# A change to a kernel

A Trainium2 kernel in Tile for eight cores. Each change is traced through the code before it is run; then its result is given, and at the end why.

## The inputs

From the reference program:

~~~python
D_MODEL = 1024
BATCH = 1
SEQ = 2048
DEPTH = 2
CHUNK = 64
PLE_DIM = 256
N_A = DEPTH // 2
N_B = DEPTH - N_A
POOL_WINDOWS = (2, 4, 8, 16)
N_POOL_GROUPS = len(POOL_WINDOWS)
POOL_GROUP_DIM = D_MODEL // N_POOL_GROUPS
POOL_WMAX = max(POOL_WINDOWS)
SB_HEADS = 16
SB_HEAD_DIM = D_MODEL // SB_HEADS
SB_SCALE = SB_HEAD_DIM ** -0.5
Q_BLOCK = 128
EPS = 1e-6
kernel_name = "yoco_pool_stickbreaking_hybrid"
_drawn_inputs = setup_float32
def setup_float32(seed: int = 0) -> dict:
    key = jax.random.key(0)
    ks = jax.random.split(key, 20)
    D, C = D_MODEL, POOL_GROUP_DIM
    f32 = jnp.float32
    def nrm(k, shape, fan_in, gain=1.0):
        return jax.random.normal(k, shape, f32) * (gain * fan_in ** -0.5)
    def gain(k, shape):
        return 1.0 + 0.05 * jax.random.normal(k, shape, f32)
    return {
        "x": jax.random.normal(ks[0], (BATCH, SEQ, D), f32),
        "p": jax.random.normal(ks[1], (DEPTH, BATCH, SEQ, PLE_DIM), f32),
        "a_norm": gain(ks[2], (N_A, D)),
        "a_w_in": nrm(ks[3], (N_A, D, 2 * D), D),
        "a_w_group": nrm(ks[4], (N_A, N_POOL_GROUPS, C, C), C),
        "a_scale": gain(ks[5], (N_A, D)),
        "a_w_out": nrm(ks[6], (N_A, D, D), D, 0.5),
        "kv_norm": gain(ks[7], (D,)),
        "w_kv": nrm(ks[8], (D, 2 * D), D),
        "k_norm": gain(ks[9], (SB_HEAD_DIM,)),
        "b_norm": gain(ks[10], (N_B, D)),
        "b_w_in": nrm(ks[11], (N_B, D, 2 * D), D),
        "b_q_norm": gain(ks[12], (N_B, SB_HEAD_DIM)),
        "b_w_out": nrm(ks[13], (N_B, D, D), D, 0.5),
        "ple_w": nrm(ks[14], (DEPTH, PLE_DIM, D), PLE_DIM, 0.5),
        "ple_gate_w": nrm(ks[15], (DEPTH, D, D), D),
    }
def setup_float32(seed=0):
    import zlib
    import numpy as np
    out = dict(_drawn_inputs(seed))
    spreads = {}
    factors = {'a_norm': 3.169,
     'a_scale': 4.426,
     'kv_norm': 6.002,
     'k_norm': 8.0,
     'b_norm': 5.954,
     'b_q_norm': 8.0}
    for name, (base, spread) in spreads.items():
        noise = np.random.default_rng([zlib.crc32(name.encode()), seed]).standard_normal(out[name].shape)
        drawn = base * np.exp(spread * noise) if base else spread * noise
        out[name] = __import__('jax').numpy.asarray(drawn.astype(out[name].dtype))
    for name, factor in factors.items():
        out[name] = (out[name] * factor).astype(out[name].dtype)
    return out
def setup_inputs():
    return {k: jnp.asarray(v).astype(jnp.bfloat16) for k, v in setup_float32(0).items()}
~~~

## The kernel

This version passes the check below.

~~~python
import numpy as np
import ml_dtypes
import concourse.bass as bass
import concourse.tile as tile
from concourse import mybir
from contextlib import ExitStack
F32 = mybir.dt.float32
BF16 = mybir.dt.bfloat16
F16 = mybir.dt.float16
I32 = mybir.dt.int32
ACT = mybir.ActivationFunctionType
ALU = mybir.AluOpType
AX = mybir.AxisListType
PSUM = bass.MemoryType.PSUM
D = 1024
KT = 8
EPS = 1e-6
NC = 8
GROUPS = [list(range(8))]
WINDOWS = (2, 4, 8, 16)
def input_shard_spec() -> dict[str, tuple]:
    return {}
def _band_tables():
    t = np.arange(128)[None, :]
    s = np.arange(128)[:, None]
    k = np.arange(16)[:, None]
    th = np.arange(16)[None, :]
    def one(first):
        main = np.zeros((128, 4, 128), np.float32)
        halo = np.zeros((32, 4, 16), np.float32)
        out = np.zeros((128, 704), np.float32)
        for g, w in enumerate(WINDOWS):
            cnt = np.minimum(t + 1, w) if first else np.full_like(t, w)
            main[:, g] = np.where((s <= t) & (s > t - w), 1.0 / cnt, 0.0) - (s == t)
            if not first:
                halo[16:, g] = np.where(k - 16 > th - w, 1.0 / w, 0.0)
        out[:, 0:512] = main.reshape(128, 512)
        out[:, 512:640] = np.eye(128)
        out[:32, 640:704] = halo.reshape(32, 64)
        return out
    return np.concatenate([one(c == 0) for c in range(NC)], axis=0)
def _const_table():
    ident = np.eye(128, dtype=np.float32)
    flip = ident[::-1].copy()
    p = np.arange(128)[:, None]
    c = np.arange(128)[None, :]
    mask = np.where(c <= p, -1e30, 0.0)
    bf = np.concatenate([ident, mask], axis=1).astype(ml_dtypes.bfloat16).view(np.uint16)
    hf = np.concatenate([ident, flip], axis=1).astype(np.float16).view(np.uint16)
    return np.concatenate([bf, hf], axis=1).view(ml_dtypes.bfloat16)
def kernel(tc: tile.TileContext, ins: dict, outs: list) -> None:
    nc = tc.nc
    out = outs[0]
    bands_d = nc.inline_tensor(_band_tables().astype(np.float16), name="bands")
    const_d = nc.inline_tensor(_const_table(), name="consts")
    pid = nc.sync.partition_id()
    outer, stage_a = ExitStack(), ExitStack()
    def pool(es, name, bufs, **kw):
        return es.enter_context(tc.tile_pool(name=name, bufs=bufs, **kw))
    cp = pool(outer, "const", 1)
    kp = pool(outer, "keep", 1)
    sp = pool(outer, "small", 2)
    b1p = pool(outer, "b1", 2)
    bk = pool(outer, "b1keep", 1)
    psB = pool(outer, "psB", 2, space=PSUM)
    wa = pool(stage_a, "wA", 1)
    aa = pool(stage_a, "actA", 1)
    psA = pool(stage_a, "psA", 3, space=PSUM)
    consts = cp.tile([128, 512], BF16, name="consts_sb")
    nc.scalar.dma_start(out=consts[:], in_=const_d[:, :])
    ident, mask = consts[:, 0:128], consts[:, 128:256]
    ident16, flip16 = consts[:, 256:384].bitcast(F16), consts[:, 384:512].bitcast(F16)
    band_sb = [cp.tile([128, 704], F16, name=f"band{h}") for h in range(2)]
    grow = cp.tile([32, 128], BF16, name="grow")
    hrow = cp.tile([2, 128], BF16, name="hrow")
    for n, src in enumerate([ins["a_norm"][0, :], ins["a_scale"][0, :], ins["b_norm"][0, :], ins["kv_norm"][:]]):
        nc.scalar.dma_start(out=grow[8 * n:8 * n + 8, :], in_=src.rearrange("(kt p) -> kt p", p=128))
    x_sb = [aa.tile([128, D], BF16, name=f"x{h}") for h in range(2)]
    xh_sb = [aa.tile([128, D], BF16, name=f"xo{h}", tag=f"sg{h}") for h in range(2)]
    warm = cp.tile([128, 1], F32, name="warm")
    nc.vector.memset(warm[:], 0.0)
    nc.scalar.activation(warm[:], warm[:], ACT.Sigmoid)
    for h in range(2):
        for q in range(1, 4):
            nc.gpsimd.memset(xh_sb[h][32 * q:32 * q + 32, :], 0.0)
    def load_x(h):
        nc.sync.dma_start(out=x_sb[h][:], in_=ins["x"][0, bass.ds(pid * 128 + 1024 * h, 128), :])
        prev = (pid + 15) % 16
        lo = prev * 128 + 96 if h == 0 else pid * 128 + 992
        nc.sync.dma_start(out=xh_sb[h][0:32, :], in_=ins["x"][0, bass.ds(lo, 32), :])
    def load_w(p_, src, cols, name, splits=1, after=None):
        w = p_.tile([128, src.shape[0] // 128, cols], BF16, tag=name, name=name)
        v = src.rearrange("(kt p) n -> p kt n", p=128)
        step = cols // splits
        for s in range(splits):
            ld = nc.sync.dma_start(out=w[:, :, s * step:(s + 1) * step], in_=v[:, :, s * step:(s + 1) * step])
            if after is not None:
                tc.add_manual_dep(ld.ins, after.ins.name,
                                  mybir.DependencyInfo(mybir.DependencyClass.Sync, mybir.DependencyReason.DATA),
                                  reason="load behind the exchange")
        return w
    load_x(0)
    nc.sync.dma_start(out=band_sb[0][:], in_=bands_d[bass.ds(pid * 128, 128), :])
    w_in = wa.tile([128, KT, 2048], BF16, name="w_in")
    w_in_v = ins["a_w_in"][0].rearrange("(kt p) n -> p kt n", p=128)
    for s in range(4):
        nc.sync.dma_start(out=w_in[:, :, s * 512:(s + 1) * 512], in_=w_in_v[:, :, s * 512:(s + 1) * 512])
        if s == 0:
            load_x(1)
            nc.sync.dma_start(out=band_sb[1][:], in_=bands_d[128:256, :])
    w_grp = wa.tile([128, 4, 2, 256], BF16, name="w_grp")
    nc.sync.dma_start(out=w_grp[:], in_=ins["a_w_group"][0].rearrange("g (ct p) d -> p g ct d", p=128))
    w_out = load_w(wa, ins["a_w_out"][0], D, "w_out", 2)
    p_sb = []
    for h in range(2):
        pt = aa.tile([128, 256], BF16, name=f"p0{h}")
        nc.sync.dma_start(out=pt[:], in_=ins["p"][0, 0, bass.ds(pid * 128 + 1024 * h, 128), :])
        p_sb.append(pt)
    for n, src in enumerate([ins["k_norm"].rearrange("(o h p) -> o h p", o=1, h=1),
                             ins["b_q_norm"].rearrange("o (h p) -> o h p", h=1)]):
        nc.sync.dma_start(out=hrow[n:n + 1, :].rearrange("o (h p) -> o h p", h=2), in_=src.to_broadcast([1, 2, 64]))
    ple0 = load_w(wa, ins["ple_w"][0], D, "ple0")
    gate0 = load_w(wa, ins["ple_gate_w"][0], D, "gate0", 2)
    w4r = bk.tile([128, KT, 512], BF16, name="w4r", tag="kv")
    w4 = kp.tile([128, KT, 512], F16, name="w4")
    for n, (src, off) in enumerate([
        (ins["b_w_in"][0], 0), (ins["w_kv"], 0), (ins["w_kv"], 1024), (ins["b_w_in"][0], 1024),
    ]):
        v = src.rearrange("(kt p) n -> p kt n", p=128)
        nc.sync.dma_start(out=w4r[:, :, n * 128:(n + 1) * 128], in_=v[:, :, bass.ds(pid * 128 + off, 128)])
    ple1 = load_w(kp, ins["ple_w"][1], D, "ple1")
    p1_sb = []
    for h in range(2):
        pt = kp.tile([128, 256], BF16, name=f"p1{h}")
        nc.sync.dma_start(out=pt[:], in_=ins["p"][1, 0, bass.ds(pid * 128 + 1024 * h, 128), :])
        p1_sb.append(pt)
    zeros = cp.tile([128, 1], F32, name="zeros")
    nc.gpsimd.memset(zeros[:], 0.0)
    gps0 = psA.tile([128, 1024], BF16, tag="d0", name="gT")
    nc.tensor.transpose(gps0[:, 0:32], grow[:], ident[0:32, 0:32])
    gains = cp.tile([128, 32], F32, name="gains")
    nc.vector.tensor_copy(gains[:], gps0[:, 0:32])
    a_norm, a_scale = gains[:, 0:8], gains[:, 8:16]
    def rsqrt(ss, n, inv, tag):
        v = sp.tile([128, n], F32, name="rs_v", tag=f"{tag}v")
        nc.vector.tensor_scalar(v[:], ss, inv, EPS, op0=ALU.mult, op1=ALU.add)
        y = sp.tile([128, n], I32, name="rs_y", tag=f"{tag}y")
        nc.vector.tensor_scalar(y[:], v[:].bitcast(I32), -0.5, float(0x5F3759DF), op0=ALU.mult, op1=ALU.add)
        yf = y[:].bitcast(F32)
        t = sp.tile([128, n], F32, name="rs_t", tag=f"{tag}t")
        for _ in range(2):
            nc.vector.scalar_tensor_tensor(t[:], yf, -0.5, v[:], op0=ALU.mult, op1=ALU.mult)
            nc.vector.tensor_tensor(t[:], t[:], yf, op=ALU.mult)
            nc.vector.scalar_tensor_tensor(yf, t[:], 1.5, yf, op0=ALU.add, op1=ALU.mult)
        return yf
    def transposes(src, perm, dst_ps, n=KT):
        for kt in range(n):
            nc.tensor.transpose(dst_ps[:, kt * 128:(kt + 1) * 128], src[:, kt * 128:(kt + 1) * 128], perm)
    class Stream:
        def __init__(self, act, ps, sfx):
            self.act, self.ps, self.sfx = act, ps, sfx
            self.n = 0
        def sb(self, shape, dtype, tag, name=None):
            self.n += 1
            return self.act.tile(shape, dtype, tag=f"{tag}{self.sfx}", name=f"{name or tag}{self.sfx}_{self.n}")
        def d(self, dtype=F32):
            self.n += 1
            return self.ps.tile([128, 512 if dtype == F32 else 1024], dtype, tag=f"d{self.sfx}",
                                name=f"d{self.sfx}_{self.n}")
    def gate_stage(S, xa, pt, ple, gate, res, ev=None, add=None):
        xab = S.sb([128, D], BF16, "xab")
        nc.scalar.copy(xab[:], xa[:])
        tps = S.d(BF16)
        transposes(xab, ident, tps)
        xaT = S.sb([128, KT, 128], BF16, "pooT")
        if ev is None:
            nc.vector.tensor_copy(xaT[:].rearrange("p a b -> p (a b)"), tps[:])
        else:
            nc.scalar.copy(xaT[:].rearrange("p a b -> p (a b)"), tps[:])
        pps = S.d(BF16)
        transposes(pt, ident, pps, 2)
        pT = S.sb([128, 2, 128], BF16, "pT")
        nc.scalar.copy(pT[:].rearrange("p a b -> p (a b)"), pps[:, 0:256])
        for n in range(2):
            sl = slice(n * 512, (n + 1) * 512)
            gps = S.d()
            for kt in range(KT):
                nc.tensor.matmul(gps[:], lhsT=xaT[:, kt, :], rhs=gate[:, kt, sl], start=kt == 0, stop=kt == KT - 1)
            sg = S.sb([128, 512], F32, "sg")
            nc.scalar.activation(sg[:], gps[:], ACT.Sigmoid)
            lps = S.d()
            for kt in range(2):
                nc.tensor.matmul(lps[:], lhsT=pT[:, kt, :], rhs=ple[:, kt, sl], start=kt == 0, stop=kt == 1)
            nc.vector.tensor_tensor(sg[:], lps[:], sg[:], op=ALU.mult)
            (add or nc.vector).tensor_tensor(res[:, sl], xa[:, sl], sg[:], op=ALU.add)
    def phase_a(h, S):
        stat = cp.tile([128, 2], F32, name=f"statA{h}")
        nc.vector.memset(stat[:], 1.0)
        junk = S.sb([128, D], BF16, "xab")
        junk2 = S.sb([128, D], BF16, "hn")
        nc.vector.tensor_tensor_reduce(junk[:], x_sb[h][:], x_sb[h][:], 1.0, 0.0, ALU.mult, ALU.add, stat[:, 0:1])
        nc.scalar.activation(junk2[0:32, :], xh_sb[h][0:32, :], ACT.Square, accum_out=stat[0:32, 1:2])
        rA = rsqrt(stat[:], 2, 1.0 / D, f"rA{h}")
        bs = S.sb([128, 704], F16, "xs")
        nc.vector.tensor_scalar(bs[:, 0:640], band_sb[h][:, 0:640], rA[:, 0:1], None, op0=ALU.mult)
        nc.vector.tensor_scalar(bs[:, 640:704], band_sb[h][:, 640:704], rA[:, 1:2], None, op0=ALU.mult)
        hpT = S.sb([128, KT, 512], F16, "hpT")
        for kt in range(KT):
            ps = S.d()
            nc.tensor.matmul(ps[:], lhsT=x_sb[h][:, kt * 128:(kt + 1) * 128], rhs=bs[:, 0:512],
                             start=True, stop=False, skip_group_check=True)
            nc.tensor.matmul(ps[:].rearrange("p (g t) -> p g t", g=4)[:, :, 0:16],
                             lhsT=xh_sb[h][:, kt * 128:(kt + 1) * 128],
                             rhs=bs[:, 640:704].rearrange("p (g t) -> p g t", g=4),
                             start=False, stop=True, skip_group_check=True)
            if kt % 2:
                nc.scalar.activation(hpT[:, kt, :], ps[:], ACT.Copy, scale=a_norm[:, kt:kt + 1])
            else:
                nc.vector.tensor_scalar(hpT[:, kt, :], ps[:], a_norm[:, kt:kt + 1], None, op0=ALU.mult)
        hT = S.sb([128, KT, 128], F16, "hT")
        for q in range(2):
            tps = S.d()
            for kt in range(4 * q, 4 * q + 4):
                nc.tensor.matmul(tps[:, (kt % 4) * 128:(kt % 4) * 128 + 128], lhsT=x_sb[h][:, kt * 128:(kt + 1) * 128],
                                 rhs=bs[:, 512:640], start=True, stop=True)
            nc.vector.tensor_tensor(hT[:, 4 * q:4 * q + 4, :], tps[:].rearrange("p (a b) -> p a b", a=4),
                                    a_norm[:, 4 * q:4 * q + 4].unsqueeze(2).to_broadcast([128, 4, 128]), op=ALU.mult)
        pooT = S.sb([128, KT, 128], F16, "pooT")
        for half in range(2):
            ps = S.d()
            for c in range(4):
                ct = half * 4 + c
                for kt in range(KT):
                    nc.tensor.matmul(ps[:, c * 128:(c + 1) * 128], lhsT=w_in[:, kt, ct * 128:(ct + 1) * 128],
                                     rhs=hpT[:, kt, (ct // 2) * 128:(ct // 2 + 1) * 128],
                                     start=kt == 0, stop=kt == KT - 1)
            nc.scalar.copy(pooT[:, half * 4:half * 4 + 4, :].rearrange("p a b -> p (a b)"), ps[:])
        zs = S.sb([128, KT, 128], F16, "zs")
        for half in range(2):
            ps = S.d()
            for c in range(4):
                ct = half * 4 + c
                for kt in range(KT):
                    nc.tensor.matmul(ps[:, c * 128:(c + 1) * 128],
                                     lhsT=w_in[:, kt, 1024 + ct * 128:1024 + (ct + 1) * 128],
                                     rhs=hT[:, kt, :], start=kt == 0, stop=kt == KT - 1)
            zsl = zs[:, half * 4:half * 4 + 4, :]
            nc.scalar.activation(zsl.rearrange("p a b -> p (a b)"), ps[:], ACT.Sigmoid)
            for c in range(4):
                ct = half * 4 + c
                nc.vector.scalar_tensor_tensor(zs[:, ct, :], ps[:, c * 128:(c + 1) * 128],
                                               a_scale[:, ct:ct + 1], zs[:, ct, :], op0=ALU.mult, op1=ALU.mult)
        yT = S.sb([128, KT, 128], F16, "hT")
        for half in range(2):
            ps = S.d()
            for c in range(4):
                dt_ = half * 4 + c
                g, dd = dt_ // 2, dt_ % 2
                for ct in range(2):
                    nc.tensor.matmul(ps[:, c * 128:(c + 1) * 128], lhsT=w_grp[:, g, ct, dd * 128:(dd + 1) * 128],
                                     rhs=pooT[:, 2 * g + ct, :], start=ct == 0, stop=ct == 1)
            nc.vector.tensor_tensor(yT[:, half * 4:half * 4 + 4, :].rearrange("p a b -> p (a b)"), ps[:],
                                    zs[:, half * 4:half * 4 + 4, :].rearrange("p a b -> p (a b)"), op=ALU.mult)
        xa = S.sb([128, D], F32, "xa")
        for n in range(2):
            ps = S.d()
            for kt in range(KT):
                nc.tensor.matmul(ps[:], lhsT=yT[:, kt, :], rhs=w_out[:, kt, n * 512:(n + 1) * 512],
                                 start=kt == 0, stop=kt == KT - 1)
            nc.vector.tensor_tensor(xa[:, n * 512:(n + 1) * 512], ps[:], x_sb[h][:, n * 512:(n + 1) * 512], op=ALU.add)
        x1 = kp.tile([128, D], F32, name=f"x1{h}")
        gate_stage(S, xa, p_sb[h], ple0, gate0, x1)
        return x1
    def phase_a_tail(h, S, x1):
        st = sp.tile([128, 1], F32, name=f"st{h}", tag=f"st{h}")
        junk = S.sb([128, D], BF16, "xab")
        nc.scalar.activation(junk[:], x1[:], ACT.Square, accum_out=st[:])
        r1 = rsqrt(st[:], 1, 1.0 / D, f"r1{h}")
        xn = S.sb([128, D], F16, "hn")
        nc.vector.tensor_scalar(xn[:], x1[:], r1[:, 0:1], None, op0=ALU.mult)
        tps = S.d(F16)
        transposes(xn, flip16, tps)
        xs = kp.tile([128, D], F16, name=f"xs{h}")
        nc.scalar.copy(xs[:], tps[:])
        return xs
    def exchange(dst, src, pattern, kind):
        with tc.collective(replica_groups=GROUPS, shared_outs=[dst], sems=1) as cc:
            (recv,) = cc.sems
            inc = cc.remote_dma_broadcast_einops(dst, src, remote_sem=recv, **{kind: pattern})
            cc.wait_inc(recv, inc, acquire=[dst], expected_ns=6500)
    for n in range(4):
        for kt in range(KT):
            gi = 16 if n in (0, 3) else 24
            nc.gpsimd.tensor_scalar(w4[:, kt, n * 128:(n + 1) * 128], w4r[:, kt, n * 128:(n + 1) * 128],
                                    gains[:, gi + kt:gi + kt + 1], 1.0, op0=ALU.mult, op1=ALU.mult)
    kv = bk.tile([128, 2, 16, 128], F16, name="kv", tag="kv")
    kT, vv = kv[:, 0], kv[:, 1]
    qp = bk.tile([128, 16, 2, 128], F16, name="qp")
    zz = bk.tile([128, 16, 128], F16, name="zz")
    qkn = [bk.tile([128, 2, 3, 128], F16, name=f"qkn{n}") for n in range(2)]
    for n in range(2):
        nc.gpsimd.memset(qkn[n][:], 0.0)
    xall = [kp.tile([128, 8, D], F16, name="xall0", tag="xall0"), None]
    x1s = [None, None]
    def rsqrt_ops(ss, n, inv, tag):
        v = sp.tile([128, n], F32, name="rs_v", tag=f"{tag}v")
        y = sp.tile([128, n], I32, name="rs_y", tag=f"{tag}y")
        t = sp.tile([128, n], F32, name="rs_t", tag=f"{tag}t")
        yf = y[:].bitcast(F32)
        ops = [
            lambda: nc.vector.tensor_scalar(v[:], ss, inv, EPS, op0=ALU.mult, op1=ALU.add),
            lambda: nc.vector.tensor_scalar(y[:], v[:].bitcast(I32), -0.5, float(0x5F3759DF), op0=ALU.mult, op1=ALU.add),
        ]
        for _ in range(2):
            ops += [
                lambda: nc.vector.scalar_tensor_tensor(t[:], yf, -0.5, v[:], op0=ALU.mult, op1=ALU.mult),
                lambda: nc.vector.tensor_tensor(t[:], t[:], yf, op=ALU.mult),
                lambda: nc.vector.scalar_tensor_tensor(yf, t[:], 1.5, yf, op0=ALU.add, op1=ALU.mult),
            ]
        return ops, yf
    class B1:
        def __init__(self, g):
            self.g = g
            self.raw = b1p.tile([128, 2, 256], F32, name=f"raw{g}", tag="raw")
            self.sq = b1p.tile([128, 2, 256], F32, name=f"sq{g}", tag="sq")
            self.ps, self.sgz = [None, None], [None, None]
        def mm(self, a, part):
            i = 2 * self.g + a
            if part == 0:
                self.ps[a] = psB.tile([128, 512], F32, tag="d", name=f"b{self.g}{a}")
            for kt in range(4 * part, 4 * part + 4):
                self.last = nc.tensor.matmul(self.ps[a][:], lhsT=xall[i // 8][:, i % 8, kt * 128:(kt + 1) * 128],
                                             rhs=w4[:, kt, :], start=kt == 0, stop=kt == KT - 1)
        def evac(self, a):
            ps, i = self.ps[a], 2 * self.g + a
            nc.scalar.copy(self.raw[:, a, :], ps[:, 0:256])
            nc.scalar.activation(self.sq[:, a, :], ps[:, 0:256], ACT.Square)
            nc.scalar.copy(vv[:, 15 - i, :], ps[:, 256:384])
            self.sgz[a] = b1p.tile([128, 128], F32, name=f"sgz{i}", tag="sgz")
            nc.scalar.activation(self.sgz[a][:], ps[:, 384:512], ACT.Sigmoid)
        def silu(self, a):
            nc.vector.tensor_tensor(zz[:, 15 - 2 * self.g - a, :], self.ps[a][:, 384:512], self.sgz[a][:], op=ALU.mult)
        def chain(self):
            ssum = sp.tile([128, 8], F32, name=f"ssum{self.g}", tag="ssum")
            ops, rr = rsqrt_ops(ssum[:], 8, 1.0 / 64, "rq")
            self.rr = rr.rearrange("p (a g) -> p a g", a=2)
            return [lambda: nc.vector.tensor_reduce(ssum[:], self.sq[:].rearrange("p a (g d) -> p (a g) d", d=64),
                                                    axis=AX.X, op=ALU.add)] + ops
        def norm(self, eng):
            qk = qkn[self.g % 2]
            for a in range(2):
                flat = qk[:, a].rearrange("p b c -> p (b c)")
                eng.tensor_tensor(
                    flat.rearrange("p (g d) -> p g d", d=64)[:, 0:4:3, :],
                    self.raw[:, a, 0:128].rearrange("p (g d) -> p g d", d=64),
                    self.rr[:, a, 0:2].unsqueeze(2).to_broadcast([128, 2, 64]), op=ALU.mult)
                eng.tensor_tensor(
                    qk[:, a, 2, :].rearrange("p (g d) -> p g d", d=64),
                    self.raw[:, a, 128:256].rearrange("p (g d) -> p g d", d=64),
                    self.rr[:, a, 2:4].unsqueeze(2).to_broadcast([128, 2, 64]), op=ALU.mult)
        def transpose(self):
            self.tps = psB.tile([128, 1024], F16, tag="d", name=f"bt{self.g}")
            for a in range(2):
                for w in range(3):
                    nc.tensor.transpose(self.tps[:, (a * 4 + w) * 128:(a * 4 + w + 1) * 128],
                                        qkn[self.g % 2][:, a, w, :], ident16)
        def place(self):
            t4 = self.tps[:].rearrange("p (a w t) -> p a w t", a=2, w=4)
            for a in range(2):
                slot = 15 - 2 * self.g - a
                nc.scalar.copy(qp[:, slot], t4[:, a, 0:2, :])
                self.placed = nc.scalar.activation(kT[:, slot, :], t4[:, a, 2, :], ACT.Copy, scale=gqk[:])
        def project_now(self):
            for a in range(2):
                self.mm(a, 0)
                self.mm(a, 1)
                self.evac(a)
                self.silu(a)
            for op in self.chain():
                op()
            self.norm(nc.vector)
    S0, S1 = Stream(aa, psA, "0"), Stream(aa, psA, "1")
    x1s[0] = phase_a(0, S0)
    xs0 = phase_a_tail(0, S0, x1s[0])
    hps = psB.tile([128, 1024], BF16, tag="d", name="hT_")
    nc.tensor.transpose(hps[:, 0:2], hrow[:], ident[0:2, 0:2])
    hg = cp.tile([128, 2], F32, name="hg")
    nc.vector.tensor_copy(hg[:], hps[:, 0:2])
    gqk = cp.tile([128, 1], F32, name="gqk")
    nc.vector.tensor_tensor(gqk[:], hg[:, 0:1], hg[:, 1:2], op=ALU.mult)
    exchange(xall[0][:], xs0[:], "R p f -> S p R f", "repeat")
    x1s[1] = phase_a(1, S1)
    b1s = [B1(0)]
    b1s[0].project_now()
    with tc.issue_after(b1s[0].last.ins):
        xs1 = phase_a_tail(1, S1, x1s[1])
    stage_a.close()
    rt = dict(reuse_waits="tile")
    bp = pool(outer, "B", 1, **rt)
    pP = pool(outer, "attP", 4, **rt)
    pa = pool(outer, "att", 4, **rt)
    fp = pool(outer, "fin", 1, **rt)
    psT = pool(outer, "psT", 2, space=PSUM, **rt)
    psO = pool(outer, "psO", 1, space=PSUM, **rt)
    psL = pool(outer, "psL", 3, space=PSUM, **rt)
    xall[1] = bp.tile([128, 8, D], F16, name="xall1", tag="xall1")
    exchange(xall[1][:], xs1[:], "R p f -> S p R f", "repeat")
    ysends = [bp.tile([128, 8, 128], F16, name=f"ys{h}") for h in range(2)]
    yrecvs = [bp.tile([128, 8, 128], F16, name=f"yr{h}") for h in range(2)]
    def final(h):
        S = Stream(fp, psB, "")
        xb = S.sb([128, D], F32, "xa")
        for n in range(2):
            ps = S.d()
            for kt in range(KT):
                nc.tensor.matmul(ps[:], lhsT=yrecvs[h][:, kt, :], rhs=b_out[:, kt, n * 512:(n + 1) * 512],
                                 start=kt == 0, stop=kt == KT - 1)
            nc.vector.tensor_tensor(xb[:, n * 512:(n + 1) * 512], ps[:], x1s[h][:, n * 512:(n + 1) * 512], op=ALU.add)
        res = S.sb([128, D], BF16, f"res{h}")
        gate_stage(S, xb, p1_sb[h], ple1, gate1, res, *((nc.scalar, nc.gpsimd) if h == 0 else ()))
        every = (kp, bp)[h].tile([128, 8, D], BF16, name=f"every{h}", tag=f"xall{h}")
        exchange(every[:], res[:], "R p f -> S p R f", "repeat")
        nc.sync.dma_start(out=out[0, h * 1024:(h + 1) * 1024, :].rearrange("(r p) f -> p r f", p=128), in_=every[:])
    def split(n, most):
        k = -(-n // most)
        return [n // k + (1 if x < n % k else 0) for x in range(k)]
    class Tile16:
        def __init__(self, i):
            self.i, self.slot, self.nblk = i, 15 - i, i + 1
            self.P, self.ops, self.first = [None, None], None, None
            self.a, self.aT, self.tps = {}, {}, {}
        def logits(self, hd, b0, nb):
            if b0 == 0:
                self.P[hd] = pP.tile([128, 2049], F32, name=f"P{self.i}{hd}", tag="P")
                nc.gpsimd.memset(self.P[hd][:, 0:1], 1.0)
            w, sl = nb * 128, self.slot + b0
            l = psL.tile([128, 512], F32, tag="l", name="l")
            nc.tensor.matmul(l[:, 0:w], lhsT=qp[:, self.slot, hd, :],
                             rhs=kT[:, sl:sl + nb, :].rearrange("p a b -> p (a b)"),
                             start=True, stop=b0 > 0, skip_group_check=True)
            if b0 == 0:
                nc.tensor.matmul(l[:, 0:128], lhsT=ident, rhs=mask, start=False, stop=True, skip_group_check=True)
            nc.scalar.activation(l[:, 0:w], l[:, 0:w], ACT.Sigmoid, scale=-0.125)
            return l
        def scan(self, hd, b0, nb, l):
            w, p0, P = nb * 128, b0 * 128, self.P[hd]
            nc.vector.tensor_tensor_scan(P[:, p0 + 1:p0 + w + 1], l[:, 0:w], zeros[:].to_broadcast([128, w]),
                                         1.0 if b0 == 0 else P[:, p0:p0 + 1], op0=ALU.mult, op1=ALU.add)
        def sub(self, hd, done, n):
            W, c0, P = n * 128, done * 128, self.P[hd]
            a = pa.tile([128, 1024], F16, name=f"a{self.i}{hd}{done}", tag="a")
            nc.gpsimd.tensor_tensor(a[:, 0:W], P[:, c0:c0 + W], P[:, c0 + 1:c0 + W + 1], op=ALU.subtract)
            self.a[hd, done] = a
        def flip(self, hd, done, n):
            tps = psT.tile([128, 1024], F16, tag="t", name="t")
            a = self.a[hd, done]
            for b in range(n):
                nc.tensor.transpose(tps[:, b * 128:(b + 1) * 128], a[:, b * 128:(b + 1) * 128], ident16)
            aT = pa.tile([128, 1024], F16, name=f"aT{self.i}{hd}{done}", tag="aT")
            nc.scalar.copy(aT[:, 0:n * 128], tps[:, 0:n * 128])
            self.aT[hd, done] = aT
        def pv(self, hd, done, n):
            if self.ops is None:
                self.ops = psO.tile([128, 128], F32, tag="o", name=f"o{self.i}")
            aT = self.aT[hd, done]
            for b in range(n):
                mm = nc.tensor.matmul(self.ops[:, hd * 64:hd * 64 + 64], lhsT=aT[:, b * 128:(b + 1) * 128],
                                      rhs=vv[:, self.slot + done + b, hd * 64:hd * 64 + 64],
                                      start=self.first is None, stop=done + b == self.nblk - 1, skip_group_check=True)
                if self.first is None:
                    self.first = mm
                elif done + b == 0:
                    tc.add_manual_dep(mm.ins, self.first.ins.name,
                                      mybir.DependencyInfo(mybir.DependencyClass.NoSync, mybir.DependencyReason.DATA),
                                      reason="the first matmul clears the bank's written bits")
        def gate(self):
            self.yrow = pa.tile([128, 128], F16, name=f"yrow{self.i}", tag="yrow")
            nc.vector.tensor_tensor(self.yrow[:], self.ops[:], zz[:, self.slot, :], op=ALU.mult)
        def turn(self):
            self.ty = psT.tile([128, 1024], F16, tag="t", name="ty")
            nc.tensor.transpose(self.ty[:, 0:128], self.yrow[:], flip16)
        def send(self):
            nc.vector.tensor_copy(ysends[self.i // 8][:, self.i % 8, :], self.ty[:, 0:128])
    pieces, start_of = [], {}
    for i in range(16):
        start_of[i] = len(pieces)
        tile_i, done = Tile16(i), 0
        for n in split(i + 1, 8):
            b0 = done
            parts = split(n, 4)
            for x, nb in enumerate(parts):
                for hd in range(2):
                    pieces.append((tile_i, hd, b0, nb, (done, n) if x == len(parts) - 1 else None))
                b0 += nb
            done += n
    N = len(pieces)
    at = {}
    def later(k, fn, *args):
        at.setdefault(k, []).append((fn, args))
    def place_b1(g, steps, chain0, per, t_step):
        box = []
        def quarter(x):
            if x == 0:
                box.append(B1(g))
                b1s.append(box[0])
            box[0].mm(x // 2, x % 2)
        for x, k in enumerate(steps):
            later(k, quarter, x)
            if x % 2:
                later(k + 1, lambda a: box[0].evac(a), x // 2)
                later(k + 2, lambda a: box[0].silu(a), x // 2)
        ops = []
        later(chain0, lambda: ops.extend(box[0].chain()))
        k = chain0
        for x in range(9):
            later(k, lambda x: ops[x](), x)
            if x % per == per - 1:
                k += 1
        later(k + 1, lambda: box[0].norm(nc.gpsimd))
        later(t_step, lambda: box[0].transpose())
        later(t_step + 1, lambda: box[0].place())
    for g in range(1, 3):
        b1s.append(B1(g))
        b1s[g].project_now()
        b1s[g - 1].transpose()
        b1s[g - 1].place()
    b_out = load_w(bp, ins["b_w_out"][0], D, "b_out", after=b1s[1].placed)
    gate1 = load_w(bp, ins["ple_gate_w"][1], D, "gate1", after=b1s[1].placed)
    later(3, lambda: b1s[2].transpose())
    later(4, lambda: b1s[2].place())
    place_b1(3, [0, 1, 2, 4], 6, 3, 12)
    place_b1(4, [5, 6, 7, 8], 11, 2, 20)
    place_b1(5, [10, 12, 14, 16], 19, 1, 32)
    place_b1(6, [20, 22, 24, 26], 29, 1, 42)
    place_b1(7, [30, 33, 36, 39], 42, 1, 56)
    later(start_of[8] + 9, lambda: exchange(yrecvs[0][:], ysends[0][:], "R p S f -> S p R f", "rearrange"))
    with tc.manual_schedule(engines={mybir.EngineType.PE, mybir.EngineType.Activation, mybir.EngineType.DVE,
                                     mybir.EngineType.Pool}):
        ls = {}
        for k in range(-2, N + 12):
            if k + 2 < N:
                t, hd, b0, nb, _ = pieces[k + 2]
                ls[k + 2] = t.logits(hd, b0, nb)
            if 0 <= k < N:
                t, hd, b0, nb, end = pieces[k]
                t.scan(hd, b0, nb, ls.pop(k))
                if end is not None:
                    t.sub(hd, *end)
                    later(k + 3 + hd, t.flip, hd, *end)
                    later(k + 4 + hd, t.pv, hd, *end)
                    if hd == 1 and sum(end) == t.nblk:
                        later(k + 6, t.gate)
                        later(k + 7, t.turn)
                        later(k + 8, t.send)
            for fn, args in at.pop(k, []):
                fn(*args)
        assert not at, at
    final(0)
    exchange(yrecvs[1][:], ysends[1][:], "R p S f -> S p R f", "rearrange")
    final(1)
    outer.close()
~~~

## The check

Each version is built for the chip and then run in the instruction-level simulator with its race detector on. The run must end, and the outputs must be finite and agree with the reference within bounds. A version can fail by a data race, a semaphore race, a deadlock, NaN or inf, wrong values, a read of memory that it has not written, or a refusal by the build. The simulator fills memory that was never written with NaN and refuses most reads of bytes that still belong to an earlier tile. Tile gives a tile its slot at its first write; tiles of one tag take their slots in the order in which the code first writes them, while other ready work may be reordered; a deadlock over slots is found when the kernel is built.

## Change 1, to the kernel above

~~~diff
--- before.py
+++ after.py
@@ -46,7 +46,11 @@
     c = np.arange(128)[None, :]
     mask = np.where(c <= p, -1e30, 0.0)
     bf = np.concatenate([ident, mask], axis=1).astype(ml_dtypes.bfloat16).view(np.uint16)
-    hf = np.concatenate([ident, flip], axis=1).astype(np.float16).view(np.uint16)
+    step = np.where(p == c + 1, 1.0, 0.0) - ident
+    edge = np.zeros((128, 256), np.float32)
+    edge[0, 0:128] = 1.0
+    edge[0, 255] = 1.0
+    hf = np.concatenate([ident, flip, step, edge], axis=1).astype(np.float16).view(np.uint16)
     return np.concatenate([bf, hf], axis=1).view(ml_dtypes.bfloat16)
 def kernel(tc: tile.TileContext, ins: dict, outs: list) -> None:
     nc = tc.nc
@@ -66,10 +70,12 @@
     wa = pool(stage_a, "wA", 1)
     aa = pool(stage_a, "actA", 1)
     psA = pool(stage_a, "psA", 3, space=PSUM)
-    consts = cp.tile([128, 512], BF16, name="consts_sb")
+    consts = cp.tile([128, 896], BF16, name="consts_sb")
     nc.scalar.dma_start(out=consts[:], in_=const_d[:, :])
     ident, mask = consts[:, 0:128], consts[:, 128:256]
     ident16, flip16 = consts[:, 256:384].bitcast(F16), consts[:, 384:512].bitcast(F16)
+    step16, ones16, edge16 = (consts[:, 512:640].bitcast(F16), consts[0:1, 640:768].bitcast(F16),
+                              consts[0:1, 768:896].bitcast(F16))
     band_sb = [cp.tile([128, 704], F16, name=f"band{h}") for h in range(2)]
     grow = cp.tile([32, 128], BF16, name="grow")
     hrow = cp.tile([2, 128], BF16, name="hrow")
@@ -293,36 +299,45 @@
             gi = 16 if n in (0, 3) else 24
             nc.gpsimd.tensor_scalar(w4[:, kt, n * 128:(n + 1) * 128], w4r[:, kt, n * 128:(n + 1) * 128],
                                     gains[:, gi + kt:gi + kt + 1], 1.0, op0=ALU.mult, op1=ALU.mult)
-    kv = bk.tile([128, 2, 16, 128], F16, name="kv", tag="kv")
-    kT, vv = kv[:, 0], kv[:, 1]
+    kvz = bk.tile([128, 3, 16, 128], F16, name="kv", tag="kv")
+    kT, vv, zz = kvz[:, 0], kvz[:, 1], kvz[:, 2]
     qp = bk.tile([128, 16, 2, 128], F16, name="qp")
-    zz = bk.tile([128, 16, 128], F16, name="zz")
     qkn = [bk.tile([128, 2, 3, 128], F16, name=f"qkn{n}") for n in range(2)]
     for n in range(2):
         nc.gpsimd.memset(qkn[n][:], 0.0)
     xall = [kp.tile([128, 8, D], F16, name="xall0", tag="xall0"), None]
     x1s = [None, None]
-    def rsqrt_ops(ss, n, inv, tag):
+    def rsqrt_ops(eng, ss, n, inv, tag):
         v = sp.tile([128, n], F32, name="rs_v", tag=f"{tag}v")
         y = sp.tile([128, n], I32, name="rs_y", tag=f"{tag}y")
         t = sp.tile([128, n], F32, name="rs_t", tag=f"{tag}t")
         yf = y[:].bitcast(F32)
         ops = [
-            lambda: nc.vector.tensor_scalar(v[:], ss, inv, EPS, op0=ALU.mult, op1=ALU.add),
-            lambda: nc.vector.tensor_scalar(y[:], v[:].bitcast(I32), -0.5, float(0x5F3759DF), op0=ALU.mult, op1=ALU.add),
+            lambda: eng.tensor_scalar(v[:], ss, inv, EPS, op0=ALU.mult, op1=ALU.add),
+            lambda: eng.tensor_scalar(y[:], v[:].bitcast(I32), -0.5, float(0x5F3759DF), op0=ALU.mult, op1=ALU.add),
         ]
+        if eng is nc.gpsimd:
+            ops.append(lambda: eng.tensor_scalar(v[:], v[:], -0.5, None, op0=ALU.mult))
         for _ in range(2):
-            ops += [
-                lambda: nc.vector.scalar_tensor_tensor(t[:], yf, -0.5, v[:], op0=ALU.mult, op1=ALU.mult),
-                lambda: nc.vector.tensor_tensor(t[:], t[:], yf, op=ALU.mult),
-                lambda: nc.vector.scalar_tensor_tensor(yf, t[:], 1.5, yf, op0=ALU.add, op1=ALU.mult),
-            ]
+            if eng is nc.gpsimd:
+                ops += [
+                    lambda: eng.tensor_tensor(t[:], yf, yf, op=ALU.mult),
+                    lambda: eng.tensor_tensor(t[:], t[:], v[:], op=ALU.mult),
+                    lambda: eng.tensor_scalar(t[:], t[:], 1.5, None, op0=ALU.add),
+                    lambda: eng.tensor_tensor(yf, t[:], yf, op=ALU.mult),
+                ]
+            else:
+                ops += [
+                    lambda: eng.scalar_tensor_tensor(t[:], yf, -0.5, v[:], op0=ALU.mult, op1=ALU.mult),
+                    lambda: eng.tensor_tensor(t[:], t[:], yf, op=ALU.mult),
+                    lambda: eng.scalar_tensor_tensor(yf, t[:], 1.5, yf, op0=ALU.add, op1=ALU.mult),
+                ]
         return ops, yf
     class B1:
         def __init__(self, g):
             self.g = g
             self.raw = b1p.tile([128, 2, 256], F32, name=f"raw{g}", tag="raw")
-            self.sq = b1p.tile([128, 2, 256], F32, name=f"sq{g}", tag="sq")
+            self.sq = b1p.tile([128, 2, 256], F32, name=f"sq{g}", tag="sq", bufs=1)
             self.ps, self.sgz = [None, None], [None, None]
         def mm(self, a, part):
             i = 2 * self.g + a
@@ -331,18 +346,22 @@
             for kt in range(4 * part, 4 * part + 4):
                 self.last = nc.tensor.matmul(self.ps[a][:], lhsT=xall[i // 8][:, i % 8, kt * 128:(kt + 1) * 128],
                                              rhs=w4[:, kt, :], start=kt == 0, stop=kt == KT - 1)
-        def evac(self, a):
-            ps, i = self.ps[a], 2 * self.g + a
+        def evac(self, a, eng):
+            ps, slot = self.ps[a], 15 - 2 * self.g - a
             nc.scalar.copy(self.raw[:, a, :], ps[:, 0:256])
-            nc.scalar.activation(self.sq[:, a, :], ps[:, 0:256], ACT.Square)
-            nc.scalar.copy(vv[:, 15 - i, :], ps[:, 256:384])
-            self.sgz[a] = b1p.tile([128, 128], F32, name=f"sgz{i}", tag="sgz")
+            if eng is nc.vector:
+                nc.scalar.activation(self.sq[:, a, :], ps[:, 0:256], ACT.Square)
+            nc.scalar.copy(kvz[:, 1:3, slot, :], ps[:, 256:512].rearrange("p (b c) -> p b c", b=2))
+            self.sgz[a] = b1p.tile([128, 128], F32, name=f"sgz{self.g}{a}", tag="sgz")
             nc.scalar.activation(self.sgz[a][:], ps[:, 384:512], ACT.Sigmoid)
-        def silu(self, a):
-            nc.vector.tensor_tensor(zz[:, 15 - 2 * self.g - a, :], self.ps[a][:, 384:512], self.sgz[a][:], op=ALU.mult)
-        def chain(self):
+        def spread(self, a, eng):
+            slot, raw = 15 - 2 * self.g - a, self.raw[:, a, :]
+            if eng is not nc.vector:
+                eng.tensor_tensor(self.sq[:, a, :], raw, raw, op=ALU.mult)
+            eng.tensor_tensor(zz[:, slot, :], zz[:, slot, :], self.sgz[a][:], op=ALU.mult)
+        def chain(self, eng):
             ssum = sp.tile([128, 8], F32, name=f"ssum{self.g}", tag="ssum")
-            ops, rr = rsqrt_ops(ssum[:], 8, 1.0 / 64, "rq")
+            ops, rr = rsqrt_ops(eng, ssum[:], 8, 1.0 / 64, "rq")
             self.rr = rr.rearrange("p (a g) -> p a g", a=2)
             return [lambda: nc.vector.tensor_reduce(ssum[:], self.sq[:].rearrange("p a (g d) -> p (a g) d", d=64),
                                                     axis=AX.X, op=ALU.add)] + ops
@@ -364,6 +383,18 @@
                 for w in range(3):
                     nc.tensor.transpose(self.tps[:, (a * 4 + w) * 128:(a * 4 + w + 1) * 128],
                                         qkn[self.g % 2][:, a, w, :], ident16)
+        def diff(self):
+            self.dps = psT.tile([128, 512], F32, tag="t", name=f"dv{self.g}")
+            for a in range(2):
+                slot, o = 15 - 2 * self.g - a, self.dps[:, (1 - a) * 128:(2 - a) * 128]
+                nc.tensor.matmul(o, lhsT=step16, rhs=vv[:, slot, :], start=a == 0, stop=slot == 15,
+                                 skip_group_check=True)
+                if slot < 15:
+                    nc.tensor.matmul(o, lhsT=edge16, rhs=vv[0:1, slot + 1, :], start=False, stop=True,
+                                     skip_group_check=True)
+        def keep_diff(self):
+            lo = 14 - 2 * self.g
+            nc.scalar.copy(dv[:, lo:lo + 2, :].rearrange("p a b -> p (a b)"), self.dps[:, 0:256])
         def place(self):
             t4 = self.tps[:].rearrange("p (a w t) -> p a w t", a=2, w=4)
             for a in range(2):
@@ -374,9 +405,9 @@
             for a in range(2):
                 self.mm(a, 0)
                 self.mm(a, 1)
-                self.evac(a)
-                self.silu(a)
-            for op in self.chain():
+                self.evac(a, nc.vector)
+                self.spread(a, nc.vector)
+            for op in self.chain(nc.vector):
                 op()
             self.norm(nc.vector)
     S0, S1 = Stream(aa, psA, "0"), Stream(aa, psA, "1")
@@ -397,7 +428,7 @@
     stage_a.close()
     rt = dict(reuse_waits="tile")
     bp = pool(outer, "B", 1, **rt)
-    pP = pool(outer, "attP", 4, **rt)
+    pP = pool(outer, "attP", 6, **rt)
     pa = pool(outer, "att", 4, **rt)
     fp = pool(outer, "fin", 1, **rt)
     psT = pool(outer, "psT", 2, space=PSUM, **rt)
@@ -405,6 +436,7 @@
     psL = pool(outer, "psL", 3, space=PSUM, **rt)
     xall[1] = bp.tile([128, 8, D], F16, name="xall1", tag="xall1")
     exchange(xall[1][:], xs1[:], "R p f -> S p R f", "repeat")
+    dv = bp.tile([128, 16, 128], F16, name="dv")
     ysends = [bp.tile([128, 8, 128], F16, name=f"ys{h}") for h in range(2)]
     yrecvs = [bp.tile([128, 8, 128], F16, name=f"yr{h}") for h in range(2)]
     def final(h):
@@ -427,12 +459,11 @@
     class Tile16:
         def __init__(self, i):
             self.i, self.slot, self.nblk = i, 15 - i, i + 1
-            self.P, self.ops, self.first = [None, None], None, None
-            self.a, self.aT, self.tps = {}, {}, {}
+            self.P, self.ops = [None, None], None
+            self.aT = {}
         def logits(self, hd, b0, nb):
             if b0 == 0:
-                self.P[hd] = pP.tile([128, 2049], F32, name=f"P{self.i}{hd}", tag="P")
-                nc.gpsimd.memset(self.P[hd][:, 0:1], 1.0)
+                self.P[hd] = pP.tile([128, 2048], F16, name=f"P{self.i}{hd}", tag="P")
             w, sl = nb * 128, self.slot + b0
             l = psL.tile([128, 512], F32, tag="l", name="l")
             nc.tensor.matmul(l[:, 0:w], lhsT=qp[:, self.slot, hd, :],
@@ -444,35 +475,26 @@
             return l
         def scan(self, hd, b0, nb, l):
             w, p0, P = nb * 128, b0 * 128, self.P[hd]
-            nc.vector.tensor_tensor_scan(P[:, p0 + 1:p0 + w + 1], l[:, 0:w], zeros[:].to_broadcast([128, w]),
-                                         1.0 if b0 == 0 else P[:, p0:p0 + 1], op0=ALU.mult, op1=ALU.add)
-        def sub(self, hd, done, n):
-            W, c0, P = n * 128, done * 128, self.P[hd]
-            a = pa.tile([128, 1024], F16, name=f"a{self.i}{hd}{done}", tag="a")
-            nc.gpsimd.tensor_tensor(a[:, 0:W], P[:, c0:c0 + W], P[:, c0 + 1:c0 + W + 1], op=ALU.subtract)
-            self.a[hd, done] = a
+            nc.vector.tensor_tensor_scan(P[:, p0:p0 + w], l[:, 0:w], zeros[:].to_broadcast([128, w]),
+                                         1.0 if b0 == 0 else P[:, p0 - 1:p0], op0=ALU.mult, op1=ALU.add)
         def flip(self, hd, done, n):
             tps = psT.tile([128, 1024], F16, tag="t", name="t")
-            a = self.a[hd, done]
+            P, c0 = self.P[hd], done * 128
             for b in range(n):
-                nc.tensor.transpose(tps[:, b * 128:(b + 1) * 128], a[:, b * 128:(b + 1) * 128], ident16)
+                nc.tensor.transpose(tps[:, b * 128:(b + 1) * 128], P[:, c0 + b * 128:c0 + (b + 1) * 128], ident16)
             aT = pa.tile([128, 1024], F16, name=f"aT{self.i}{hd}{done}", tag="aT")
             nc.scalar.copy(aT[:, 0:n * 128], tps[:, 0:n * 128])
             self.aT[hd, done] = aT
         def pv(self, hd, done, n):
             if self.ops is None:
                 self.ops = psO.tile([128, 128], F32, tag="o", name=f"o{self.i}")
+                nc.tensor.matmul(self.ops[:], lhsT=ones16, rhs=vv[0:1, self.slot, :], start=True, stop=False,
+                                 skip_group_check=True)
             aT = self.aT[hd, done]
             for b in range(n):
-                mm = nc.tensor.matmul(self.ops[:, hd * 64:hd * 64 + 64], lhsT=aT[:, b * 128:(b + 1) * 128],
-                                      rhs=vv[:, self.slot + done + b, hd * 64:hd * 64 + 64],
-                                      start=self.first is None, stop=done + b == self.nblk - 1, skip_group_check=True)
-                if self.first is None:
-                    self.first = mm
-                elif done + b == 0:
-                    tc.add_manual_dep(mm.ins, self.first.ins.name,
-                                      mybir.DependencyInfo(mybir.DependencyClass.NoSync, mybir.DependencyReason.DATA),
-                                      reason="the first matmul clears the bank's written bits")
+                nc.tensor.matmul(self.ops[:, hd * 64:hd * 64 + 64], lhsT=aT[:, b * 128:(b + 1) * 128],
+                                 rhs=dv[:, self.slot + done + b, hd * 64:hd * 64 + 64],
+                                 start=False, stop=done + b == self.nblk - 1, skip_group_check=True)
         def gate(self):
             self.yrow = pa.tile([128, 128], F16, name=f"yrow{self.i}", tag="yrow")
             nc.vector.tensor_tensor(self.yrow[:], self.ops[:], zz[:, self.slot, :], op=ALU.mult)
@@ -480,25 +502,23 @@
             self.ty = psT.tile([128, 1024], F16, tag="t", name="ty")
             nc.tensor.transpose(self.ty[:, 0:128], self.yrow[:], flip16)
         def send(self):
-            nc.vector.tensor_copy(ysends[self.i // 8][:, self.i % 8, :], self.ty[:, 0:128])
+            nc.scalar.copy(ysends[self.i // 8][:, self.i % 8, :], self.ty[:, 0:128])
     pieces, start_of = [], {}
     for i in range(16):
         start_of[i] = len(pieces)
-        tile_i, done = Tile16(i), 0
-        for n in split(i + 1, 8):
-            b0 = done
-            parts = split(n, 4)
-            for x, nb in enumerate(parts):
-                for hd in range(2):
-                    pieces.append((tile_i, hd, b0, nb, (done, n) if x == len(parts) - 1 else None))
-                b0 += nb
-            done += n
+        tile_i, parts, done, b0 = Tile16(i), split(i + 1, 4), 0, 0
+        for x, nb in enumerate(parts):
+            b0 += nb
+            end = (done, b0 - done) if x % 2 or x == len(parts) - 1 or i == 15 else None
+            for hd in range(2):
+                pieces.append((tile_i, hd, b0 - nb, nb, end))
+            done = b0 if end else done
     N = len(pieces)
     at = {}
     def later(k, fn, *args):
         at.setdefault(k, []).append((fn, args))
     def place_b1(g, steps, chain0, per, t_step):
-        box = []
+        box, eng = [], nc.vector if g < 5 else nc.gpsimd
         def quarter(x):
             if x == 0:
                 box.append(B1(g))
@@ -507,33 +527,43 @@
         for x, k in enumerate(steps):
             later(k, quarter, x)
             if x % 2:
-                later(k + 1, lambda a: box[0].evac(a), x // 2)
-                later(k + 2, lambda a: box[0].silu(a), x // 2)
+                later(k + 1, lambda a: box[0].evac(a, eng), x // 2)
+                later(k + 2, lambda a: box[0].spread(a, eng), x // 2)
         ops = []
-        later(chain0, lambda: ops.extend(box[0].chain()))
+        def chain_step(first):
+            if first:
+                ops.extend(box[0].chain(eng))
+            for _ in range(per if eng is nc.vector else 9):
+                if ops:
+                    ops.pop(0)()
         k = chain0
-        for x in range(9):
-            later(k, lambda x: ops[x](), x)
-            if x % per == per - 1:
-                k += 1
-        later(k + 1, lambda: box[0].norm(nc.gpsimd))
+        for x in range(0, 9, per):
+            later(k, chain_step, x == 0)
+            k += 1
+        later(k, lambda: box[0].norm(nc.gpsimd))
         later(t_step, lambda: box[0].transpose())
+        later(t_step, lambda: box[0].diff())
         later(t_step + 1, lambda: box[0].place())
+        later(t_step, lambda: box[0].keep_diff())
     for g in range(1, 3):
         b1s.append(B1(g))
         b1s[g].project_now()
         b1s[g - 1].transpose()
         b1s[g - 1].place()
+        b1s[g - 1].diff()
+        b1s[g - 1].keep_diff()
     b_out = load_w(bp, ins["b_w_out"][0], D, "b_out", after=b1s[1].placed)
     gate1 = load_w(bp, ins["ple_gate_w"][1], D, "gate1", after=b1s[1].placed)
     later(3, lambda: b1s[2].transpose())
+    later(3, lambda: b1s[2].diff())
     later(4, lambda: b1s[2].place())
+    later(3, lambda: b1s[2].keep_diff())
     place_b1(3, [0, 1, 2, 4], 6, 3, 12)
     place_b1(4, [5, 6, 7, 8], 11, 2, 20)
     place_b1(5, [10, 12, 14, 16], 19, 1, 32)
     place_b1(6, [20, 22, 24, 26], 29, 1, 42)
     place_b1(7, [30, 33, 36, 39], 42, 1, 56)
-    later(start_of[8] + 9, lambda: exchange(yrecvs[0][:], ysends[0][:], "R p S f -> S p R f", "rearrange"))
+    later(start_of[8] + 7, lambda: exchange(yrecvs[0][:], ysends[0][:], "R p S f -> S p R f", "rearrange"))
     with tc.manual_schedule(engines={mybir.EngineType.PE, mybir.EngineType.Activation, mybir.EngineType.DVE,
                                      mybir.EngineType.Pool}):
         ls = {}
@@ -545,13 +575,12 @@
                 t, hd, b0, nb, end = pieces[k]
                 t.scan(hd, b0, nb, ls.pop(k))
                 if end is not None:
-                    t.sub(hd, *end)
-                    later(k + 3 + hd, t.flip, hd, *end)
-                    later(k + 4 + hd, t.pv, hd, *end)
+                    later(k + 1, t.flip, hd, *end)
+                    later(k + 3, t.pv, hd, *end)
                     if hd == 1 and sum(end) == t.nblk:
-                        later(k + 6, t.gate)
-                        later(k + 7, t.turn)
-                        later(k + 8, t.send)
+                        later(k + 4, t.gate)
+                        later(k + 5, t.turn)
+                        later(k + 5, t.send)
             for fn, args in at.pop(k, []):
                 fn(*args)
         assert not at, at
~~~

### Trace

1. The hunks, in order.
 - `_const_table`: adds `step` [128,128] and `edge` [128,256]; 896 columns in all.
 - `consts`: [128,896], with views `step16`, `ones16`, `edge16`.
 - `kvz`: [128,3,16,128] F16 under tag "kv" (shared with `w4r`); `zz` becomes its third plane.
 - `rsqrt_ops`: takes an engine, with a longer Pool form.
 - `B1`: `sq` gets `bufs=1`; `evac` and `spread` replace `evac` and `silu`.
 - `diff`, `keep_diff`: a psT tile tag "t", into new tile `dv` in pool B.
 - `project_now`: follows the new methods. `pP`: bufs 6, with P now [128,2048] F16.
 - `Tile16`: memset and `sub` go; `flip` reads P; `pv` gains a K=1 matmul and loses its manual dependency; `send` moves to ScalarE.
 - Pieces are split by 4; `place_b1` and the offsets of flip, pv, gate, turn, send and the exchange change.

2. Algebra. Formerly the sum ran over (P[j]-P[j+1])·v[j] with P[0]=1. Now `P[:, p0:p0 + w]` stores the old P[j+1]. Summation by parts gives v[0] + Σ P'[j]·(v[j+1]-v[j]), with v past the end zero. `step` has 1 at p==c+1 and -1 at p==c, so as lhsT it yields v[m+1]-v[m]. Row 127 lacks its plus term. `edge[0, 255]` is column 640+255=895, element 127 of `edge16`, and adds `vv[0:1, slot + 1, :]`. Slot 15 skips it, giving -v at the end. `ones16` adds v[0] to every row. The algebra agrees.

3. Numbers. Do half-precision P and dv lose too much? Masked columns give sigmoid exactly 1, so P stays exactly 1. With v near 6, a dv near 8 rounds by about 2e-3, and 128 of these add to roughly 0.02. Query and key gains make the logits' spread near 64, so P soon falls to about 0 and later terms add no error. The carry `P[:, p0 - 1:p0]` is rounded to F16 once per chunk, relative 2^-11. A [P,1] operand may be read at its own 2-byte dtype, as the Trainium skill's VectorE page states. PSUM sums in fp32. The error is of bf16 size.

4. `kvz`. Does anyone read plane 2 before it is written? `evac` copies ps 256:512 into `kvz[:, 1:3, slot, :]`; w4 columns 256:384 are v and 384:512 are z. `spread` multiplies zz by sgz in place afterwards, and `gate` reads last. These are tracked SBUF accesses. The tag grows from 8192 to 12288 bytes, and the separate zz of 4096 is gone. Closed.

5. `diff` and written bits. The a=0 matmul on columns 128:256 has start=True and clears the bank. The a=1 matmul on 0:128 has start=False, finds clear bits and overwrites. The edge matmuls add on their own columns. Could a=1 be issued first, since the columns are disjoint and no manual dependency ties them? Inside the manual schedule the PE follows code order. For g=0 and g=1, outside it, a=0 needs `vv` slot 15-2g, copied by ScalarE before slot 14-2g, and it comes earlier in the code, so it is ready no later. Whether a=1 could be issued first there is a small remaining doubt. `keep_diff` writes `dv[:, lo:lo + 2]` with lo=14-2g: dps 0:128 is a=1, slot lo; 128:256 is a=0, slot lo+1. The order is correct.

6. `pv`. The removed manual dependency guarded hd=1's first matmul. The K=1 matmul now writes all 128 columns of `self.ops[:]` with start=True, so both heads overlap it and are ordered after it. Operands lie on partition 0, F16 on both sides. Legal.

7. Piece counts. Tiles 0-3 give 2 pieces, 4-7 give 4, 8-11 give 6, 12-15 give 8. Starts: 8 at tile 4, 16 at 6, 24 at 8, 36 at 10, 48 at 12, 64 at 14; N=80. Formerly tiles 9 to 11 had 8 each, so later tiles now start earlier while t_steps stand still. Logits issue two steps ahead: at 6, 14, 22, 34, 46, 62. Placements are at 4, 13, 21, 33, 43, 57. Each precedes; the tightest margin is one step. `keep_diff` at 3, 12, 20, 32, 42, 56 precedes any pv. Tile 8 splits as [3,3,3]: ends (0,6) and (6,3). Tile 15 ends at (0,4),(4,4),(8,4),(12,4). No chunk exceeds 1024 columns.

8. Chain lengths. VectorE has 9 operations: per=3 takes 3 steps, per=2 takes 5. Pool has 12: 9 are popped in the first step and 3 in the second. Norm lands at 9, 16, 28, 38, 51, before transposes at 12, 20, 32, 42, 56. The Pool Newton step uses v scaled by -0.5 only after y is formed: y·(1.5-0.5·v·y²). Correct. Its operands are all SBUF, as Pool requires.

9. `sq` with one buffer: is a cycle possible? First writes against the previous reduce: g4 evac at 7 after 6; g5 spread at 14 after 11; g6 at 24 after 19; g7 at 35 after 29. Each reduce follows its own last writer: 5, 9, 18, 28, 41 against 6, 11, 19, 29, 42. The wait always points backwards. `raw`: g5 at 13 after norm 9, g6 at 23 after 16, g7 at 34 after 28. Closed.

10. PSUM rings. psB at step 3: bt2 needs b30, evacuated at 2. At step 12: b50 and bt3 hold both slots, and b51 waits until 14, after place at 13. At 20: bt4 and b60. At 32: b70 and bt5, placed at 33, before b71 at 36. psT users copy out in the same step. psO has one slot: tile 0's gate at 5 is registered at k=1, tile 1's pv at 5 at k=2, so the gate comes first. In general both fall on K+4 with the gate registered earlier. No cycle.

11. Tail and exchange. Tile 7's last piece is 23, its send at 28; the exchange is at 31. Piece 79 gives flip 80, pv 82, gate 83, send 84; the loop reaches 91, so `at` empties. P with 6 buffers spans three tiles; tile i is flipped before tile i+3 scans.

12. Space. P goes from four tiles of 8196 to six of 4096, the "a" tag goes, dv adds 4096, consts add 768, `sq` drops 2048. It shrinks.

13. Weighing. No certain fault was met. The doubts are the builder's view of an F16 scan output and initial value, and the a=1 matmul outside the manual schedule. The riskiest new access is the start=False write in `diff`, closed by `start=a == 0` coming first on PE. The forecast is a pass.

Verdict before the run: it passes the check (chance of passing: 80 in 100).

### Result

The version passed the check.

## Why change 1 passed

A near version deadlocked:

~~~text
concourse.bass_interp.DeadlockException: Deadlock detected!
Tile t_1435 (needed by I-1436, InstMatmult from kernel.py::484) is waiting for a slot of tag 't' (without tag= or offset=, a tile's tag is its name) of pool 'psT' (bufs=2); all of that tag's slots are held by dv3_1422, ty_1433.
If the tiles on a line above must be live at the same time, raise bufs= for their tag or give some of them another tag.
Core 0, ins I-1437, InstMatmult from kernel.py::484 deadlocked waiting for instruction I-1436, InstMatmult from kernel.py::484 to start in instruction I-1437
[cut]
~~~

From that version to this one:

~~~diff
--- before.py
+++ after.py
@@ -545,5 +545,5 @@
         later(t_step, lambda: box[0].diff())
         later(t_step + 1, lambda: box[0].place())
-        later(t_step + 1, lambda: box[0].keep_diff())
+        later(t_step, lambda: box[0].keep_diff())
     for g in range(1, 3):
         b1s.append(B1(g))
@@ -558,5 +558,5 @@
     later(3, lambda: b1s[2].diff())
     later(4, lambda: b1s[2].place())
-    later(4, lambda: b1s[2].keep_diff())
+    later(3, lambda: b1s[2].keep_diff())
     place_b1(3, [0, 1, 2, 4], 6, 3, 12)
     place_b1(4, [5, 6, 7, 8], 11, 2, 20)
@@ -581,5 +581,5 @@
                         later(k + 4, t.gate)
                         later(k + 5, t.turn)
-                        later(k + 6, t.send)
+                        later(k + 5, t.send)
             for fn, args in at.pop(k, []):
                 fn(*args)
~~~

The place most easily broken is the two-slot ring of psT tag "t", which the change loads more heavily: `diff` adds a `dv` tile beside the `t` and `ty` tiles. Inside the manual schedule each listed engine follows code order, so when both slots are held by tiles whose readers would otherwise stand behind the third tile's own copy on their engine, at least one of those readers must be issued before this two-slot ring asks for a third tile. In the passing version each user is copied out in the step where it is filled: `keep_diff` is registered at `t_step` (and at 3 for group 2), `send` at `k + 5` beside `turn`, and `flip` copies inside itself.

The near version put `keep_diff` and `send` one step later. Its message names the holders, `dv3_1422` and `ty_1433`, and a third tile waiting for tag 't'. At step 12 `bt3`'s group runs `diff`; tile 4's last piece is 11, giving `turn` at 16 and a flip at 12, while tile 3's last piece is 7, so `turn` also falls at 12. `dv3` and `ty` then held both slots while the flip of piece 11 needed one in the same step, with both releasing copies due at 13 behind it. Both run on ScalarE, behind that flip's own copy into `aT`, and that copy waits for the flip's transposes. With the edits to `place_b1` and to `send` the two copies come at 12, ahead of the flip; the third edit moves group 2's copy from 4 to 3.

On a chip. No chip run of this version is shown, and a pass in the simulator leaves that open.

The trace in hindsight. The forecast was right. Step 10 decided it: "psT users copy out in the same step", a condition that the near version broke, and its message reports the deadlock on that ring. One sentence is false: step 10's "In general both fall on K+4". That holds only where the next tile's first piece carries an end, which is so for tiles 1 to 3 and 15; for tiles 4 to 14 the first end comes two pieces later, so their first `pv` falls on K+6, after the gate at K+4. The conclusion that the gate comes first stands. Step 7's "Formerly tiles 9 to 11 had 8 each" holds: by `split(i + 1, 8)` then by 4, tile 8 had 5+4 blocks and 6 pieces, and tiles 9 (5,5), 10 (6,5) and 11 (6,6) had 8 each. Step 11's "P with 6 buffers spans three tiles" holds. The result settles step 13's doubt on the F16 scan in the checker, and step 5's doubt.

To carry over. When a change adds users to a PSUM tag inside a manually scheduled region, list by step every tile of that tag with the step of its last reader, and check that no step asks for another tile before an earlier reader in code order has freed a slot.
